# A change to a kernel

A Trainium2 kernel in raw Bass. Each change is traced through the code before it is run; then its result is given, and at the end why.

## The inputs

From the reference program:

~~~python
D_MODEL = 2048
BATCH = 1
SEQ = 256
DEPTH = 1
DEC_BATCH = 8
DEC_SEQ = 4
PAST_LEN = 2048
PAGE_SIZE = 128
MIX_WIDTH = D_MODEL
GLA_WIDTH = MIX_WIDTH // 2
GLA_HEADS = 4
GLA_DV = GLA_WIDTH // GLA_HEADS
GLA_DK = GLA_DV // 2
GLA_GATE_RANK = 16
GLA_TAU = 16.0
GLA_CHUNK = 16
MOBA_WIDTH = MIX_WIDTH - GLA_WIDTH
MOBA_HEADS = 8
MOBA_DH = MOBA_WIDTH // MOBA_HEADS
MOBA_BLOCK = 256
MOBA_TOPK = 3
MOBA_QBLOCK = 16
PEER_HEADS = 8
PEER_NKEYS = 128
PEER_EXPERTS = PEER_NKEYS * PEER_NKEYS
PEER_TOPK = 16
PEER_QDIM = 128
PEER_TOKEN_BLOCK = 128
PLE_DIM = 256
RMS_EPS = 1e-6
IN_WIDTHS = (GLA_HEADS * GLA_DK, GLA_HEADS * GLA_DK, GLA_WIDTH, GLA_WIDTH, GLA_GATE_RANK,
             MOBA_WIDTH, MOBA_WIDTH, MOBA_WIDTH)
IN_TOTAL = sum(IN_WIDTHS)
kernel_name = 'hymba_gla_moba_peer_decode_step'
_drawn_inputs = setup_inputs
def setup_inputs(seed: int = 0) -> dict:
    key = jax.random.key(seed)
    ks = jax.random.split(key, 24)
    n_pages = PAST_LEN // PAGE_SIZE
    n_used = DEC_BATCH * n_pages
    n_phys = n_used + (n_used + 3) // 4
    D = D_MODEL
    gla_k = GLA_HEADS * GLA_DK
    def nrm(k, shape, s=1.0):
        return s * jax.random.normal(k, shape, jnp.float32)
    return {
        'x_prompt': nrm(ks[0], (BATCH, SEQ, D)),
        'x_sample': nrm(ks[1], (DEC_BATCH, DEC_SEQ, D)),
        'cache_k': nrm(ks[2], (DEPTH, n_phys, PAGE_SIZE, MOBA_HEADS, MOBA_DH)),
        'cache_v': nrm(ks[3], (DEPTH, n_phys, PAGE_SIZE, MOBA_HEADS, MOBA_DH)),
        'state_gla': nrm(ks[4], (DEPTH, DEC_BATCH, GLA_HEADS, GLA_DK, GLA_DV)),
        'page_table': jax.random.permutation(ks[5], n_phys)[:n_used].reshape(DEC_BATCH, n_pages).astype(jnp.int32),
        'p_prompt': nrm(ks[6], (DEPTH, BATCH, SEQ, PLE_DIM)),
        'p_sample': nrm(ks[7], (DEPTH, DEC_BATCH, DEC_SEQ, PLE_DIM)),
        'g_mix': 1.0 + nrm(ks[8], (DEPTH, D), 0.1),
        'w_in': nrm(ks[9], (DEPTH, D, IN_TOTAL), D ** -0.5),
        'w_gate_up': nrm(ks[10], (DEPTH, GLA_GATE_RANK, gla_k), GLA_GATE_RANK ** -0.5),
        'b_gate': nrm(ks[11], (DEPTH, gla_k), 0.1),
        'g_gla_out': 1.0 + nrm(ks[12], (DEPTH, GLA_DV), 0.1),
        'w_out': nrm(ks[13], (DEPTH, MIX_WIDTH, D), MIX_WIDTH ** -0.5),
        'g_ffn': 1.0 + nrm(ks[14], (DEPTH, D), 0.1),
        'w_peer_q': nrm(ks[15], (DEPTH, D, PEER_HEADS * PEER_QDIM), D ** -0.5),
        'peer_sub_keys': nrm(ks[16], (DEPTH, PEER_HEADS, 2, PEER_NKEYS, PEER_QDIM // 2), (PEER_QDIM // 2) ** -0.5),
        'peer_u': nrm(ks[17], (DEPTH, PEER_EXPERTS, D), D ** -0.5),
        'peer_v': nrm(ks[18], (DEPTH, PEER_EXPERTS, D), PEER_HEADS ** -0.5),
        'w_ple_gate': nrm(ks[19], (DEPTH, D, D), D ** -0.5),
        'w_ple_proj': nrm(ks[20], (DEPTH, PLE_DIM, D), PLE_DIM ** -0.5),
        'g_final': 1.0 + nrm(ks[21], (D,), 0.1),
    }
def setup_inputs(seed=0):
    import zlib
    import numpy as np
    out = dict(_drawn_inputs(seed))
    spreads = {}
    factors = {}
    for name, (base, spread) in spreads.items():
        noise = np.random.default_rng([zlib.crc32(name.encode()), seed]).standard_normal(out[name].shape)
        drawn = base * np.exp(spread * noise) if base else spread * noise
        out[name] = __import__('jax').numpy.asarray(drawn.astype(out[name].dtype))
    for name, factor in factors.items():
        out[name] = (out[name] * factor).astype(out[name].dtype)
    return out
~~~

## The kernel

This version passes the check below. Parts that the changes do not touch are left out, as marked.

~~~python
from contextlib import ExitStack
import numpy as np
import concourse.bass as bass
from concourse import mybir
F32 = mybir.dt.float32
I32 = mybir.dt.int32
U32 = mybir.dt.uint32
ALU = mybir.AluOpType
ACT = mybir.ActivationFunctionType
AX = mybir.AxisListType
P = 128
D = 2048
KT = D // P
T = 256
DB, TQ = 8, 4
TS = DB * TQ
N = T + TS
PAST, PAGE = 2048, 128
NPG = PAST // PAGE
NBLK = PAST // 256
GH, GDK, GDV = 4, 128, 256
MH, DH = 8, 128
RANK = 16
PH, PK, PKEYS = 8, 16, 128
NEXP = PKEYS * PKEYS
HK = PH * PK
PLE = 256
EPS = 1e-6
NEG = -1e30
LOW = -3e38
SCALE = float(DH) ** -0.5
QG, KG, RG, VG, VM, QM, KM = 0, 4, 8, 16, 24, 32, 40
OT = VG
NIN = 48
NMO = 24
GT3 = (NIN - NMO) // DB
NOUT, NPQ, NPLE = 16, 8, 16
SLOTS = 4
WT = KT * P
WS = WT + KT * RANK
UNITS = 8
NU = 2 * P + TS
LAG = 20
UR, VR = 7, 5
EVEN = 2 * P - LAG
ROWS_AFTER = (0, 0, 0, 0, 0, 0, 0, 0, 3, 3, 3, 3, 3, 3, 3, 3)
GATE_ORDER = (3, 7, 11, 15, 14, 0, 1, 2, 4, 5, 6, 8, 9, 10, 12, 13)
TRANSIENT = 5
EMB_AT = (176, 184, 192, 200, 208, 244, 248, 252, 254)
LEVELS = (1, 2, 3, 4, 5, 6, 7)
NCONST = 12
class Link:
    def __init__(self, eng, sem):
        self.eng, self.sem, self.n, self.turn, self.per = eng, sem, 0, None, 0
    def count(self):
        return self.n if self.turn is None else self.turn * self.per + self.n
    def __call__(self, ins):
        self.n += 1
        ins.then_inc(self.sem, 1)
        self.eng.wait_ge(self.sem, self.count())
    def enter(self, turn, per):
        self.turn, self.per, self.first = turn, per, self.n
    def leave(self, turns):
        assert self.n - self.first == self.per, (self.n - self.first, self.per)
        self.n = self.first + turns * self.per
        self.turn = None
def program(nc, A, O):
    ctx = ExitStack()
    with ctx:
        def sb(name, shape, dt=F32):
            return ctx.enter_context(nc.sbuf_tensor(name, shape, dt))
        def sem(name):
            return ctx.enter_context(nc.semaphore(name))
        xT = sb("xT", [P, KT, N])
        aT = sb("aT", [P, KT, N])
        wring = sb("wring", [P, SLOTS, WS])
        big = sb("big", [P, 28160])
        ident = sb("ident", [P, P])
        ones = sb("ones", [P, P])
        masks = sb("masks", [P, len(LEVELS), P])
        subk = sb("subk", [P, PH, PKEYS])
        states = sb("states", [P, 3, GH * GDV])
        rstd = sb("rstd", [P, N])
        gmix = sb("gmix", [P, KT])
        gffn = sb("gffn", [P, KT])
        gfin = sb("gfin", [P, KT])
        ggla = sb("ggla", [P, 2])
        bgate = sb("bgate", [P, GH])
        pages = sb("pages", [1, DB * NPG], I32)
        small = sb("small", [P, 64])
        ebend = sb("ebend", [P, GH, DB])
        qe = sb("qe", [P, GH, TS])
        tokb = sb("tokb", [TS, DB])
        fold = sb("fold", [P, TS])
        proj = big[:, 0:NIN * N].rearrange("p (j n) -> p j n", n=N)
        vnat = big[:, NIN * N:NIN * N + 3 * D].rearrange("p (t c) -> p t c", c=D)
        kring = big[:, NIN * N + 3 * D:NIN * N + 3 * D + 8 * 1024].rearrange("p (g h k) -> p g h k", g=8, h=MH)
        vring = ([wring[:, SLOTS - 1, j * 1024:(j + 1) * 1024] for j in range(2)] + [states[:, j, :] for j in (1, 2)] +
                 [vnat[:, t, 0:1024] for t in range(3)] + [subk[:, :, :].rearrange("p h k -> p (h k)")])
        flatx = xT[:, :, :].rearrange("p k n -> p (k n)")
        flata = aT[:, :, :].rearrange("p k n -> p (k n)")
        chunk = [r[:, i * GH * N:(i + 1) * GH * N].rearrange("p (h n) -> p h n", n=N)
                 for r in (flatx, flata) for i in range(4)]
        cumb, dist_e, eq, ek, qs, ks = chunk[0:6]
        osq = flatx[:, 0:8 * N].rearrange("p (j n) -> p j n", n=N)
        st = states[:, :, :].rearrange("p s c -> p (s c)")
        gatt, gatt_s, gatt_top = st[:, 0:1024], st[0:TS, 1024:1152], st[:, 1152:1664]
        gtmp, gtmp_s = st[:, 1664:2688], st[0:TS, 2688:2816]
        gsp = st[:, 1024:2048]
        pdist = flata[:, 2304:2688]
        pbias = [flata[:, 2688 + i * 384:3072 + i * 384] for i in range(2)]
        pprob = [flata[:, 3456 + i * 384:3840 + i * 384] for i in range(2)]
        kflat = big[:, NIN * N + 3 * D:NIN * N + 3 * D + 8 * 1024]
        gstate = [kflat[:, i * 1024:(i + 1) * 1024] for i in range(2)]
        vb = [kflat[0:TS, (2 + i) * 1024:(3 + i) * 1024] for i in range(2)]
        kend = kflat[:, 4096:4096 + 3 * 512].rearrange("p (t c) -> p t c", c=512)
        kendT = kflat[:, 5632:5632 + GH * N].rearrange("p (h n) -> p h n", n=N)
        pprobT = [kflat[:, 6784 + i * 384:7168 + i * 384] for i in range(2)]
        late = flatx[:, GH * N:]
        sbias, sprob, sprobT, so = (late[:, a:b] for a, b in ((0, 512), (512, 1024), (1024, 1536), (1536, 2560)))
        sown = late[0:TS, 2560:2560 + DB * TS].rearrange("p (b k) -> p b k", k=TS)
        sownp, sownT = late[0:TS, 2816:2848], late[0:TS, 2848:2880]
        rows = late[:, 2880:3072]
        rowpair = [rows[:, i * TS:(i + 1) * TS] for i in range(2)]
        rowof = [rows[:, (2 + i) * TS:(3 + i) * TS] for i in range(4)]
        torows = late[0:TS, 3072:3072 + 3 * P]
# ... lines 127 to 187 left out
        passing = [late0, st[:, 0:D], late1]
        homes = [passing[p % 3] for p in range(8)] + [uring[(NU - UR + i) % UR] for i in range(UR)] + [cnat[:, 2, :]]
        again = [vring2[(NU - VR + i) % VR] for i in range(VR)]
        assert len(homes) == KT and len(again) == TRANSIENT
        home_of = {j: (again + homes[TRANSIENT:])[p] for p, j in enumerate(GATE_ORDER)}
# ... lines 193 to 207 left out
        ps = ctx.enter_context(nc.psum_tensor("ps", [P, 8, 512], F32))
        epsc = small[:, 20:21]
        def sems(text):
            return [sem(n) for n in text.split()]
# ... lines 212 to 241 left out
        u_in = [sem(f"u_in{k}") for k in range(UR)]
        vt_in = [sem(f"vt_in{k}") for k in range(VR)]
        top_done, exp_done, late_idx, u_read, gelu_done, coef_done = sems("top_done exp_done late_idx u_read gelu_done coef_done")
        diag_set, pe_units, yn_out, yt_mm, yt_out = sems("diag_set pe_units yn_out yt_mm yt_out")
# ... lines 246 to 255 left out
        HS_OUT, HST_MM, HST_OUT, GATES_MM, GATES_OUT, HS_NEW, HS_SQ, SS_MM, SS_OUT, YS_READY = range(1, 11)
        block = ctx.enter_context(nc.Block())
        TT = [(0, P), (P, P), (T, TS)]
        NG = NPG // 4
        W_OUT, W_PQ = NMO // SLOTS, (NMO + NOUT) // SLOTS
        n_pages = A["kT"].shape[0]
        tile_of = lambda j: min(j // P, 2)
        turns = NU // UNITS
        heads = 2 * PH
        tops = [0, 1]
        for i in range(1, heads):
            tops += [i + 1] * (i + 1 < heads) + [heads + i - 1] * (i <= PH)
        exps = []
        for i in range(heads):
            exps += [i] + [heads + i - 2] * (2 <= i <= PH + 1)
        def then_plain(eng):
            eng.sem_inc(waits_over, 1)
        @block.sync
        def _(sp):
# ... lines 275 to 281 left out
            def weights(turn, width, src, first):
                for k in range(SLOTS):
                    sp.wait_ge(w_slots_free, (turn + first) * SLOTS + k + 1)
                    sp.dma_start(wring[:, k, 0:width], src[bass.ds(turn * SLOTS + k, 1), :, :]
                                 .rearrange("a p w -> p (a w)")).then_inc(w_in[k], 16)
            def k_pages(b, *groups):
                for g in groups:
                    sp.wait_ge(k_free, b * NG + g + 1)
                    for pg in range(4):
                        page = sp.value_load(pages[0:1, bass.ds(b * NPG + g * 4 + pg, 1)], min_val=0, max_val=n_pages - 1)
                        sp.dma_start(kring[:, (g % 2) * 4 + pg, :, :].rearrange("p h k -> p (h k)"),
                                     A["kT"][bass.ds(page, 1), :, :].rearrange("a p c -> p (a c)")).then_inc(k_in[g % 2], 16)
            def v_pages(b, *pairs):
                for g in pairs:
                    sp.wait_ge(v_free, b * 2 * NG + g + 1)
                    for pg in range(2):
                        page = sp.value_load(pages[0:1, bass.ds(b * NPG + g * 2 + pg, 1)], min_val=0, max_val=n_pages - 1)
                        sp.dma_start(vring[(g % 4) * 2 + pg],
                                     A["v"][bass.ds(page, 1), :, :].rearrange("a p c -> p (a c)")).then_inc(v_in[g % 4], 16)
            def gla_weights(b, j):
                sp.wait_ge(gproj_free, b * GT3 + j + 1)
                sp.dma_start(wring[:, j, 0:WT], A["w_in"][bass.ds(b * GT3 + j, 1), :, :]
                             .rearrange("a p w -> p (a w)")).then_inc(gproj_in[j], 16)
# ... lines 305 to 366 left out
                    sp.wait_ge(gs_out, 1)
                    sp.dma_start(O["s_prompt"], gsp).then_inc(kv_stored, 16)
            sp.dma_start(pleT, A["pleT"]).then_inc(ple_in, 16)
            sp.wait_ge(top_done, tops.index(heads + PH - 1) + 1)
            for k in range(2):
                sp.dma_start(pnat[k], A["w_pp"][:, k, :]).then_inc(ple_in, 16)
            sp.dma_start(gfins, A["g_fins"]).then_inc(ple_in, 16)
            sp.dma_start(alike2, A["alike"]).then_inc(ple_in, 16)
            for p in range(NPLE):
                if p == 0:
                    sp.wait_ge(emb_mm, len(EMB_AT))
                if p == 2:
                    sp.wait_ge(yt_mm, 2)
                if 3 <= p < 8:
                    sp.wait_ge(tile_mm, p - 2)
                if 8 <= p < 8 + UR:
                    sp.wait_ge(u_read, NU - UR + (p - 8) + 1)
                if p == 8 + UR:
                    sp.wait_ge(u_read, NU)
                sp.dma_start(homes[p], A["w_ple"][GATE_ORDER[p], :, :]).then_inc(wple_in[p][0], 16)
            for p in range(TRANSIENT):
                sp.wait_ge(pe_units, NU - VR + p + 1)
                sp.dma_start(again[p], A["w_ple"][GATE_ORDER[p], :, :]).then_inc(again_in[p], 16)
            for q in range(4):
                sp.wait_ge(y_ready, 4 * q + 4)
                sp.dma_start(O["y"][:, :, 512 * q:512 * q + 512], embt[:, :, 512 * q:512 * q + 512]).then_inc(stored, 16)
            sp.wait_ge(sample_step, YS_READY)
            sp.dma_start(O["y_s"], hs).then_inc(stored, 16)
            sp.wait_ge(stored, 80)
        @block.gpsimd
        def _(pool):
            pool.memset(ones[:, :], 1.0).then_inc(ones_set, 1)
            def state_load(b, par):
                pool.dma_start(gstate[par], A["s0"][bass.ds(b, 1), :, :].rearrange("a p c -> p (a c)")).then_inc(state_in[par], 16)
            def state_store(b, par):
                pool.wait_ge(state_new, b + 1)
                then_plain(pool)
                pool.dma_start(O["s_new"][bass.ds(b, 1), :, :].rearrange("a p c -> p (a c)"), gstate[par]).then_inc(state_out, 16)
                pool.wait_ge(state_out, (b + 1) * 16)
                then_plain(pool)
            pool.wait_ge(sot_mm, DB)
            state_load(0, 0)
            state_load(1, 1)
            with pool.Fori(0, DB // 2 - 1) as i:
                for par in range(2):
                    state_store(2 * i + par, par)
                    state_load(2 * i + 2 + par, par)
            for par in range(2):
                state_store(DB - 2 + par, par)
            pool.memset(small[:, 21:22], 0.0).then_inc(states_gone, 1)
            def gather_u(j):
                if j < 2 * P and j % PK == 0:
                    pool.wait_ge(top_done, tops.index(j // PK) + 1)
                if j == 2 * P:
                    pool.wait_ge(late_idx, 1)
                if j >= UR:
                    pool.wait_ge(u_read, j - UR + 1)
                then_plain(pool)
                pool.indirect_dma_start(uring[j % UR], None, A["u"],
                                        bass.IndirectOffsetOnAxis(ap=eidx[:, j:j + 1], axis=0)).then_inc(u_in[j % UR], 16)
            def gather_v(j):
                before = j - VR
                if before >= 0:
                    pool.wait_ge(pe_units, before + 1)
                then_plain(pool)
                pool.indirect_dma_start(vring2[j % VR], None, A["vt"],
                                        bass.IndirectOffsetOnAxis(ap=eidx[:, j:j + 1], axis=0)).then_inc(vt_in[j % VR], 16)
            for j in range(LAG):
                gather_u(j)
            for j in range(EVEN):
                if j == 1:
                    pool.wait_ge(query_mm, NPQ)
                if j == 3:
                    pool.wait_ge(cn_mm, 12)
                gather_u(j + LAG)
                gather_v(j)
            for j in range(EVEN, 2 * P):
                gather_v(j)
                if (j - EVEN) % 2:
                    gather_u(2 * P + (j - EVEN) // 2)
            for j in range(2 * P + LAG // 2, NU):
                gather_u(j)
            for j in range(2 * P, NU):
                gather_v(j)
        @block.scalar
        def _(act):
            own = Link(act, act_own)
            for q in range(4):
                act.dma_start(xT[:, 4 * q:4 * q + 4, :], A["xT"][:, 4 * q:4 * q + 4, :]).then_inc(x_in[q], 16)
            def root(n):
                act.wait_ge(sum_sq, n)
                act.activation(rstd[:, :], ps[:, 7, 0:N], ACT.Sqrt, bias=epsc, scale=1.0 / D).then_inc(roots, 1)
            def copy_out(i, first, dst):
                for k in range(SLOTS):
                    act.wait_ge(w_slots_free, (i + first) * SLOTS + k + 1 + SLOTS)
                    act.activation(dst[:, bass.ds(i * SLOTS + k, 1), :].rearrange("p a n -> p (a n)"), ps[:, k, 0:N],
                                   ACT.Copy).then_inc(banks_free, 1)
            def values_out(q0):
                for t, (lo, n) in enumerate(TT):
                    for q in range(2):
                        m = 6 * (q0 == 0) + 2 * t + q
                        act.wait_ge(vt_done, m + 1)
                        act.activation(vnat[0:n, t, (q0 + q) * 512:(q0 + q + 1) * 512], ps[0:n, m % 4, :], ACT.Copy).then_inc(vt_out, 1)
            act.wait_ge(eps_set, 1)
            for q in range(4):
                act.wait_ge(x_in[q], 16)
                act.activation(sq1[:, 4 * q:4 * q + 4, :], xT[:, 4 * q:4 * q + 4, :], ACT.Square).then_inc(squares, 1)
            root(1)
            act.wait_ge(z_done, 1)
            act.activation(zT, ps[0:RANK, 6, 0:N], ACT.Copy).then_inc(z_out, 1)
            act.wait_ge(const_in, 16 * NCONST)
            act.wait_ge(gate_mm, 1)
            for h in range(GH):
                act.activation(eq[:, h, :], ps[:, 4 + h, 0:N],
                               ACT.Identity, bias=bgate[:, h:h + 1]).then_inc(gate_out, 1)
            act.wait_ge(gate_out, GH)
            own(act.activation(ek, eq, ACT.Abs))
            own(act.activation(ek, ek, ACT.Exp, scale=-1.0))
            act.activation(ek, ek, ACT.Ln, bias=1.0).then_inc(loga_ln, 1)
            with act.Fori(0, NMO // SLOTS) as i:
                copy_out(i, 0, proj[:, NIN - NMO:NIN, :])
            values_out(2)
            def gla_out(b, j):
                act.wait_ge(gproj_free, b * GT3 + j + 1 + GT3)
                act.activation(proj[:, bass.ds(b * GT3 + j, 1), :].rearrange("p a n -> p (a n)"), ps[:, 3, 0:N], ACT.Copy).then_inc(gbank_free, 1)
            with act.Fori(0, DB) as b:
                gla_out(b, 0)
                act.wait_ge(sc_out, b + 1)
                act.activation(sprob, sprob, ACT.Exp, bias=small[:, 16:17], accum_out=small[:, 17:18]).then_inc(sx_done, 1)
                act.activation(sownp, sownp, ACT.Exp, bias=small[0:TS, 16:17], accum_out=small[0:TS, 19:20]).then_inc(sx_done, 1)
                gla_out(b, 1)
                act.wait_ge(pT_mm, b + 1)
                act.activation(sprobT, ps[:, 4, :], ACT.Copy).then_inc(pT_out, 1)
                act.activation(sownT, ps[0:TS, 5, 0:TS], ACT.Copy).then_inc(pT_out, 1)
                gla_out(b, 2)
                act.wait_ge(pv_done, b + 1)
                act.wait_ge(rden_done, b + 1)
                act.activation(so[:, 0:512], ps[:, 6, :], ACT.Copy, scale=small[:, 18:19]).then_inc(so_out, 1)
                act.activation(so[:, 512:1024], ps[:, 7, :], ACT.Copy, scale=small[:, 18:19]).then_inc(so_out, 1)
            values_out(0)
            act.activation(proj[:, RG:RG + 8, :], proj[:, RG:RG + 8, :], ACT.Silu).then_inc(silu_done, 1)
            act.wait_ge(kend_in, 1)
            act.activation(kendT, kendT, ACT.Exp).then_inc(kexp_out, 1)
            act.activation(qe[:, :, :], cumb[:, :, T:N], ACT.Exp).then_inc(kexp_out, 1)
            act.activation(ebend[:, :, :], cumb[:, :, T + TQ - 1:N:TQ], ACT.Exp).then_inc(kexp_out, 1)
            def decays(m):
                n = N if m < 2 else T
                act.wait_ge(exps_in, m + 1)
                act.activation(eq[:, :, 0:n], dist_e[:, :, 0:n], ACT.Relu, scale=-1.0)
                own(act.activation(ek[:, :, 0:n], dist_e[:, :, 0:n], ACT.Relu))
                act.activation(eq[:, :, 0:n], eq[:, :, 0:n], ACT.Exp, scale=-1.0)
                act.activation(ek[:, :, 0:n], ek[:, :, 0:n], ACT.Exp, scale=-1.0).then_inc(exps_out, 1)
            def prompt_exps(h):
                s = h % 2
                if h >= 2:
                    act.wait_ge(pq_s, h - 1)
                act.activation(pbias[s], pdist, ACT.Copy, scale=2.0 ** (-8.0 * (h + 1) / MH)).then_inc(pb_done, 1)
                act.wait_ge(pq_s, h + 1)
                for q, (lo, n) in enumerate(((0, P), (P, 2 * P))):
                    act.activation(pprob[s][:, lo:lo + n], pprob[s][:, lo:lo + n], ACT.Exp, bias=small[:, 4 * s + q:4 * s + q + 1],
                                   accum_out=small[:, 8 + 4 * s + q:9 + 4 * s + q]).then_inc(pe_done, 1)
            def prompt_copies(h):
                act.wait_ge(pt_mm, h + 1)
                act.activation(pprobT[h % 2], ps[:, 7, 0:384], ACT.Copy).then_inc(pt_out, 1)
                act.wait_ge(po_mm, h + 1)
                act.activation(proj[:, OT + 8 + h, 0:T], ps[:, 7, 0:T], ACT.Copy).then_inc(po_out, 1)
# ... lines 533 to 553 left out
            def query_copied(h):
                act.wait_ge(query_mm, h + 1)
                act.activation(qpT[:, h, :], ps[:, h % 2, 0:N], ACT.Copy).then_inc(query_out, 1)
            def scores_copied(h):
                act.wait_ge(score_mm, h + 1)
                for hf in range(2):
                    act.activation(scores01[:, h, :, hf, :], ps[:, 2 + 2 * (h % 2) + hf, 0:2 * P].rearrange("p (t k) -> p t k", k=P),
                                   ACT.Copy).then_inc(score_out, 1)
            def turned(t):
                for q in range(4):
                    act.wait_ge(cn_mm, 4 * t + q + 1)
                    act.activation(cnat[:, t, q * 512:(q + 1) * 512], ps[:, 4 + q, :], ACT.Copy).then_inc(cn_out, 1)
            def exponentials(head):
                c = slice(head * PK, (head + 1) * PK)
                act.wait_ge(top_done, tops.index(head) + 1)
                act.activation(weight[:, c], topv[:, c], ACT.Exp, bias=negm[:, head:head + 1],
                               accum_out=rsum[:, head:head + 1]).then_inc(exp_done, 1)
            def gelu(turn_):
                c = slice(turn_ * UNITS, (turn_ + 1) * UNITS)
                act.wait_ge(u_read, (turn_ + 1) * UNITS)
                act.activation(ghid[:, c], hid[:, c], ACT.Gelu).then_inc(gelu_done, 1)
            query_copied(0)
            scores_copied(0)
            turned(0)
            for h in range(1, NPQ):
                query_copied(h)
                if h >= 2:
                    scores_copied(h - 1)
                if h == 3:
                    exponentials(0)
                if h == 6:
                    gelu(0)
            scores_copied(NPQ - 1)
            turned(1)
            act.wait_ge(states_gone, 1)
            act.wait_ge(kv_stored, 16 * 5)
            for q in range(4):
                act.wait_ge(score_mm, PH + q + 1)
                act.activation(scores2[:, q // 2, 4 * (q % 2):4 * (q % 2) + 4].rearrange("p a k -> p (a k)"), ps[:, q, :], ACT.Copy).then_inc(score_out, 1)
            turned(2)
            def embedding_out(m):
                act.wait_ge(emb_mm, m + 1)
                if m < 4:
                    act.activation(cnat[:, 0, m * 512:(m + 1) * 512], ps[:, 1 + m % 3, :], ACT.Copy).then_inc(emb_out, 1)
                elif m == 4:
                    act.activation(embs, ps[:, 1 + m % 3, :], ACT.Copy).then_inc(emb_out, 1)
                else:
                    act.wait_ge(u_read, 2 * P)
                    act.activation(cnat[:, 1, (m - 5) * 512:(m - 4) * 512], ps[:, 1 + m % 3, :], ACT.Copy).then_inc(emb_out, 1)
            def diagonals(a, b):
                for j in range(a, b):
                    act.wait_ge(coef_done, j // UNITS + 1)
                    if j >= 4:
                        act.wait_ge(pe_units, j - 3)
                    token, n = (ident, P) if j < 2 * P else (fold, TS)
                    act.activation(diag[:, j % 4, 0:n], token[:, :], ACT.Copy, scale=coef[:, j:j + 1]).then_inc(diag_set, 1)
                    if j - 2 in EMB_AT[:-1]:
                        embedding_out(EMB_AT.index(j - 2))
            def natural_out(t):
                act.wait_ge(pe_units, (t + 1) * P)
                for c in range(4):
                    act.activation(ynat[t][:, c * 512:(c + 1) * 512], ps[:, 4 * t + c, :], ACT.Copy).then_inc(yn_out, 1)
            def square(j):
                act.wait_ge(el_done, j + 1)
                if j >= 2:
                    act.wait_ge(sq_summed, j - 1)
                act.activation(pairs(sqr[j % 2]), emb[:, GATE_ORDER[j], :, :], ACT.Square).then_inc(sqr_done, 1)
            for turn_ in range(2 * heads):
                if turn_ >= 2:
                    diagonals((turn_ - 2) * UNITS, (turn_ - 1) * UNITS)
                    if turn_ - 2 == P // UNITS:
                        natural_out(0)
                if turn_ % 2 == 0 and turn_ > 0:
                    exponentials(turn_ // 2)
                if turn_ % 2 and 2 <= turn_ // 2 <= PH + 1:
                    exponentials(heads + turn_ // 2 - 2)
                if turn_:
                    gelu(turn_)
            diagonals(2 * P - 2 * UNITS, 2 * P)
            embedding_out(len(EMB_AT) - 1)
            natural_out(1)
            gelu(2 * heads)
            done = 2 * P
            for j in range(NPLE):
                diagonals(done, done + ROWS_AFTER[j])
                done += ROWS_AFTER[j]
                act.wait_ge(tile_mm, j + 1)
                if j >= 2:
                    act.wait_ge(gate_done, j - 1)
                act.activation(gate[j % 2], ps[:, 4 + j % 4, 0:T], ACT.Sigmoid).then_inc(sig_done, 1)
                if j:
                    square(j - 1)
                if j in (0, 3, 6):
                    gelu(2 * heads + 1 + j // 3)
            square(NPLE - 1)
            act.wait_ge(ssq_mm, 1)
            act.activation(rstd[:, 0:T], ps[:, 3, 0:T], ACT.Sqrt, bias=epsc, scale=1.0 / D).then_inc(roots, 1)
            diagonals(done, NU)
            act.wait_ge(pe_units, NU)
            act.wait_ge(u_read, NU)
            act.activation(hs, ps[:, 0, :], ACT.Copy).then_inc(sample_step, 1)
            act.wait_ge(sample_step, HST_MM)
            act.activation(hsT, ps[:, 1, :], ACT.Copy).then_inc(sample_step, 1)
            act.wait_ge(sample_step, GATES_MM)
            act.activation(gates, ps[:, 2, :], ACT.Sigmoid).then_inc(sample_step, 1)
            act.wait_ge(sample_step, HS_NEW)
            act.activation(junk, hs, ACT.Square, accum_out=ssum).then_inc(sample_step, 1)
            act.wait_ge(sample_step, SS_MM)
            act.activation(ssum, ps[:, 1, 0:1], ACT.Sqrt, bias=epsc, scale=1.0 / D).then_inc(sample_step, 1)
        @block.tensor
        def _(pe):
            for s_, n in ((w_slots_free, SLOTS), (banks_free, SLOTS), (k_free, 2), (v_free, 4), (sot_out, 1),
                          (gproj_free, GT3), (gbank_free, 1)):
                pe.sem_inc(s_, n)
            def sum_squares(n):
                pe.wait_ge(sq_added, n)
                pe.matmul(ps[:, 7, 0:N], ones[:, :], rstd[:, :], start=True, stop=True).then_inc(sum_sq, 1)
            def tiles(i, first, rhs, normed_first=None):
                for k in range(SLOTS):
                    pe.wait_ge(w_in[k], (i + first + 1) * 16)
                    pe.wait_ge(banks_free, (i + first) * SLOTS + k + 1)
                    for kt in range(KT):
                        if k == 0 and normed_first is not None:
                            pe.wait_ge(normed, normed_first + kt + 1)
                        mm = pe.matmul(ps[:, k, 0:N], wring[:, k, kt * P:(kt + 1) * P], rhs[:, kt, :],
                                       start=(kt == 0), stop=(kt == KT - 1))
                    mm.then_inc(w_slots_free, 1)
            pe.wait_ge(ones_set, 1)
            sum_squares(1)
            pe.wait_ge(const_in, 16 * NCONST)
            for kt in range(KT):
                pe.wait_ge(normed, kt + 1)
                mm = pe.matmul(ps[0:RANK, 6, 0:N], wz[:, kt, :], aT[:, kt, :], start=(kt == 0), stop=(kt == KT - 1))
            mm.then_inc(z_done, 1)
            pe.wait_ge(z_out, 1)
            for h in range(GH):
                mm = pe.matmul(ps[:, 4 + h, 0:N], wgu[:, h * P:(h + 1) * P], zT, start=True, stop=True)
            mm.then_inc(gate_mm, 1)
            with pe.Fori(0, NMO // SLOTS) as i:
                tiles(i, 0, aT)
            def turn_values(q0):
                for t, (lo, n) in enumerate(TT):
                    for q in range(2):
                        m = 6 * (q0 == 0) + 2 * t + q
                        if m >= 4:
                            pe.wait_ge(vt_out, m - 3)
                        for f in range(4):
                            mm = pe.transpose(ps[0:n, m % 4, f * P:(f + 1) * P], proj[:, VG + 4 * (q0 + q) + f, lo:lo + n], ident[:, :])
                        mm.then_inc(vt_done, 1)
            pe.wait_ge(banks_free, SLOTS + NMO)
            turn_values(2)
            pe.wait_ge(vt_out, 6)
            def pages_scores(b, g):
                if g == 0:
                    pe.wait_ge(qp_done, b + 1)
                pe.wait_ge(k_in[g % 2], (b * 2 + g // 2 + 1) * 64)
                for h in range(MH):
                    for j in range(4):
                        mm = pe.matmul(ps[j * TS:(j + 1) * TS, 0, g * PAGE:(g + 1) * PAGE], qpad[:, h * TS:(h + 1) * TS],
                                       kring[:, (g % 2) * 4 + j, h, :], start=(h == 0), stop=(h == MH - 1), tile_position=(0, j * TS))
                mm.then_inc(k_free, 1)
                if g == NG - 1:
                    for h in range(MH):
                        mm = pe.matmul(ps[0:TS, 1, 0:TS], qpad[:, h * TS:(h + 1) * TS], proj[:, KM + h, T:N], start=(h == 0), stop=(h == MH - 1))
                    mm.then_inc(qk_done, 1)
            def block_sums(b):
                pe.wait_ge(psum_in, b + 1)
                for a in range(2):
                    mm = pe.matmul(ps[0:TS, 2, a:NBLK:2], rowpair[a], psum8[:, 0:NG], start=True, stop=True)
                mm.then_inc(bsum_mm, 1)
            def masks_back(b):
                pe.wait_ge(sel_in, b + 1)
                for a in range(2):
                    mm = pe.matmul(ps[:, 2, 0:NG], torows[:, a * P:(a + 1) * P], s8[:, 40 + a:48:2], start=(a == 0), stop=(a == 1))
                mm.then_inc(sel_mm, 1)
            def row_maxima(b):
                pe.wait_ge(max_in, b + 1)
                for j in range(4):
                    mm = pe.matmul(ps[0:TS, 2, j:j + 1], rowof[j], psum8[:, 4:5], start=True, stop=True)
                mm.then_inc(max_mm, 1)
            def maximum_back(b):
                pe.wait_ge(top_in, b + 1)
                pe.matmul(ps[:, 2, 0:1], torows[:, 2 * P:3 * P], s8[:, 48:49], start=True, stop=True).then_inc(top_mm, 1)
            def turn(b):
                pe.wait_ge(sx_done, 2 * b + 2)
                then_plain(pe)
                for g in range(NG):
                    pe.transpose(ps[:, 4, g * P:(g + 1) * P], sprob[:, g * PAGE:(g + 1) * PAGE], ident[:, :])
                pe.transpose(ps[0:TS, 5, 0:TS], sownp, ident[0:TS, 0:TS]).then_inc(pT_mm, 1)
                pe.matmul(ps[:, 2, 0:1], alike, small[:, 17:18], start=True, stop=False)
                pe.matmul(ps[:, 2, 0:1], torows[:, 2 * P:3 * P], small[0:TS, 19:20], start=False, stop=True).then_inc(den_mm, 1)
            def gla_tile(b, j, second):
                if not second:
                    pe.wait_ge(gproj_in[j], (b + 1) * 16)
                    pe.wait_ge(gbank_free, b * GT3 + j + 1)
                for kt in range(KT // 2 * second, KT // 2 * (1 + second)):
                    mm = pe.matmul(ps[:, 3, 0:N], wring[:, j, kt * P:(kt + 1) * P], aT[:, kt, :],
                                   start=(kt == 0), stop=(kt == KT - 1))
                if second:
                    mm.then_inc(gproj_free, 1)
# ... lines 754 to 771 left out
            def own_heads(b):
                pe.wait_ge(so_out, 2 * b + 2)
                pe.wait_ge(sot_out, b + 1)
                for h in range(MH):
                    mm = pe.matmul(ps[:, 1, TS + h * TQ:TS + (h + 1) * TQ], so[:, h * DH:(h + 1) * DH], fold[:, h * TQ:(h + 1) * TQ], start=True, stop=True)
                mm.then_inc(sot_mm, 1)
            def request(b, heads=True, following=2):
                gla_tile(b, 0, 0)
                if following > 0:
# ... lines 781 to 789 left out
                maximum_back(b)
                if heads:
                    own_heads(b - 1)
                gla_tile(b, 1, 1)
                turn(b)
                gla_tile(b, 2, 0)
                def early(b):
                    if following > 1:
                        pages_scores(b + 2, 0)
                    if following > 0:
                        block_sums(b + 1)
# ... lines 801 to 804 left out
            block_sums(0)
            request(0, heads=False)
            with pe.Fori(1, DB - 2) as b:
                request(b)
# ... lines 809 to 841 left out
            def prompt_scores(h):
                if h:
                    pe.wait_ge(pq_s, h)
                pe.matmul(ps[:, 6, 0:P], proj[:, QM + h, 0:P], proj[:, KM + h, 0:P], start=True, stop=True)
                pe.matmul(ps[:, 6, P:3 * P], proj[:, QM + h, P:T], proj[:, KM + h, 0:T], start=True, stop=True).then_inc(pq_mm, 1)
# ... lines 847 to 894 left out
            def out_half(k, half):
                for kt in range(8 * half, 8 * half + 8):
                    if not half:
                        pe.wait_ge(og_done, kt + 1)
                    mm = pe.matmul(ps[:, k, 0:N], wring[:, k, kt * P:(kt + 1) * P], proj[:, OT + kt, :], start=(kt == 8), stop=(kt == 7))
                if not half:
                    mm.then_inc(w_slots_free, 1)
# ... lines 902 to 995 left out
            def back(t):
                pe.wait_ge(yn_out, 4 * t + 4)
                for kt in range(KT):
                    mm = pe.transpose(ps[:, 4 * t + kt // 4, (kt % 4) * P:(kt % 4 + 1) * P], ynat[t][:, kt * P:(kt + 1) * P], ident[:, :])
                mm.then_inc(yt_mm, 1)
            def prompt_rows(a, b):
                for j in range(a, b):
                    t = j // P
                    pe.wait_ge(diag_set, j + 1)
                    pe.wait_ge(vt_in[j % VR], (j // VR + 1) * 16)
                    for c in range(4):
                        mm = pe.matmul(ps[:, 4 * t + c, :], diag[:, j % 4, :], vring2[j % VR][:, c * 512:(c + 1) * 512],
                                       start=(j % P == 0), stop=(j % P == P - 1), skip_group_check=True)
                    mm.then_inc(pe_units, 1)
            def sample_residual():
                pe.wait_ge(yt_out, 1)
                for f in range(4):
                    for c in range(4):
                        pe.matmul(ps[c * TS:(c + 1) * TS, 0, f * P:(f + 1) * P], xT[:, 4 * c + f, T:N], ident[:, :],
                                  start=(f == 0), stop=False, tile_position=(0, c * TS), skip_group_check=True)
            def sample_rows(a, b):
                for j in range(a, b):
                    pe.wait_ge(diag_set, j + 1)
                    pe.wait_ge(vt_in[j % VR], (j // VR + 1) * 16)
                    for c in range(4):
                        mm = pe.matmul(ps[c * TS:(c + 1) * TS, 0, :], diag[:, j % 4, 0:TS], vring2[j % VR][:, c * 512:(c + 1) * 512],
                                       start=False, stop=(j == NU - 1), tile_position=(0, c * TS), skip_group_check=True)
                    mm.then_inc(pe_units, 1)
            def gate_tile(j):
                pe.wait_ge(*wple_in[j])
                if j >= 4:
                    pe.wait_ge(sig_done, j - 3)
                for kt in range(KT):
                    mm = pe.matmul(ps[:, 4 + j % 4, 0:T], homes[j][:, kt * P:(kt + 1) * P], xT[:, kt, 0:T], start=(kt == 0), stop=(kt == KT - 1))
                mm.then_inc(tile_mm, 1)
# ... lines 1031 to 1041 left out
            done = 2 * P
            for j in range(NPLE):
                gate_tile(j)
                sample_rows(done, done + ROWS_AFTER[j])
                done += ROWS_AFTER[j]
            pe.wait_ge(sq_summed, NPLE)
            pe.matmul(ps[:, 3, 0:T], ones[:, :], sqa, start=True, stop=True).then_inc(ssq_mm, 1)
            sample_rows(done, NU)
            pe.wait_ge(sample_step, HS_OUT)
            for f in range(4):
# ... lines 1052 to 1067 left out
        def _(dve):
            own = Link(dve, dve_own)
            dve.memset(epsc, EPS).then_inc(eps_set, 1)
            def normalise(n, src, dst, gain, then):
                dve.wait_ge(roots, n)
                own(dve.reciprocal(rstd[:, :], rstd[:, :]))
                for kt in range(KT):
                    dve.scalar_tensor_tensor(out=dst[:, kt, :], in0=src[:, kt, :], scalar=gain[:, kt:kt + 1],
                                             in1=rstd[:, :], op0=ALU.mult, op1=ALU.mult).then_inc(then, 1)
            def add_square(x_):
                own(dve.tensor_tensor(sqt, x_, x_, ALU.mult))
                own(dve.tensor_tensor(rstd[:, :], rstd[:, :], sqt, ALU.add))
# ... lines 1080 to 1109 left out
            def queries(b):
                dve.tensor_copy(qpad.rearrange("p (h x) -> p h x", x=TS + TQ)[:, :, 0:TQ],
                                proj[:, QM:QM + MH, bass.ds(T + b * TQ, TQ)]).then_inc(qp_done, 1)
# ... lines 1113 to 1145 left out
            def heads_out(b):
                dve.wait_ge(sot_mm, b + 1)
                dve.tensor_copy(proj[:, OT + 8:OT + 16, bass.ds(T + b * TQ, TQ)],
                                ps[:, 1, TS:2 * TS].rearrange("p (h t) -> p h t", t=TQ)).then_inc(sot_out, 1)
# ... lines 1150 to 1168 left out
            def distances(m):
                B = 2 << m
                n = N if m < 2 else T
                blocks = lambda a: a.rearrange("p (c x) -> p c x", x=B)
                for h in range(GH):
                    src = blocks(cumb[:, h, 0:n])
                    ins = dve.tensor_tensor(blocks(dist_e[:, h, 0:n]), src, src[:, :, B // 2 - 1:B // 2].broadcast_to([P, n // B, B]), ALU.subtract)
                ins.then_inc(exps_in, 1)
            def decayed(m):
                n = N if m < 2 else T
                dve.wait_ge(exps_out, m + 1)
                dve.tensor_tensor(qs[:, :, 0:n], proj[:, QG:QG + 4, 0:n], eq[:, :, 0:n], ALU.mult)
                dve.tensor_tensor(ks[:, :, 0:n], proj[:, KG:KG + 4, 0:n], ek[:, :, 0:n], ALU.mult).then_inc(lev_in, 1)
                dve.wait_ge(lev_in, m + 2)
# ... lines 1183 to 1201 left out
            def own_values(b):
                dve.tensor_scalar(vb[b % 2], vnat[0:TS, 2, 0:1024], tokb[:, b:b + 1], None, ALU.mult).then_inc(vb_done, 1)
            def request_state(b):
                dve.wait_ge(state_mm, b + 1)
                dve.tensor_copy(proj[:, OT:OT + 8, T + b * TQ:T + (b + 1) * TQ], ps[:, 3, 0:8 * TQ].rearrange("p (j t) -> p j t", t=TQ))
                for h in range(GH):
                    s_ = gstate[b % 2][:, h * GDV:(h + 1) * GDV]
                    ins = dve.scalar_tensor_tensor(out=s_, in0=s_, scalar=ebend[:, h, b:b + 1],
                                                   in1=ps[:, 4 + h // 2, (h % 2) * GDV:(h % 2 + 1) * GDV], op0=ALU.mult, op1=ALU.add)
                ins.then_inc(state_new, 1)
# ... lines 1212 to 1220 left out
            def prompt_probabilities(h):
                s = h % 2
                dve.wait_ge(pe_done, 2 * h + 2)
                own(dve.reciprocal(small[:, 8 + 4 * s:10 + 4 * s], small[:, 8 + 4 * s:10 + 4 * s]))
                dve.tensor_scalar(pprob[s][:, 0:P], pprob[s][:, 0:P], small[:, 8 + 4 * s:9 + 4 * s], None, ALU.mult)
                dve.tensor_scalar(pprob[s][:, P:3 * P], pprob[s][:, P:3 * P], small[:, 9 + 4 * s:10 + 4 * s], None, ALU.mult).then_inc(pp_done, 1)
# ... lines 1227 to 1294 left out
            def top_lists(head):
                scores = scores01[:, head % PH, head // PH] if head < heads else scores2[:, :, head - heads]
                own(dve.tensor_copy(two, scores))
                then_plain(dve)
                top16([two[:, s] for s in range(2)], [half[:, s] for s in range(2)], [halfi[:, s] for s in range(2)])
                own(dve.tensor_copy(halff, halfi))
# ... lines 1301 to 1322 left out
            def weights_of(head):
                c = slice(head * PK, (head + 1) * PK)
                dve.wait_ge(exp_done, exps.index(head) + 1)
                own(dve.reciprocal(rsum[:, head:head + 1], rsum[:, head:head + 1]))
                own(dve.tensor_scalar(weight[:, c], weight[:, c], rsum[:, head:head + 1], None, ALU.mult))
            def coefficients(turn_):
                c = slice(turn_ * UNITS, (turn_ + 1) * UNITS)
                dve.wait_ge(gelu_done, turn_ + 1)
                dve.tensor_tensor(coef[:, c], weight[:, c], ghid[:, c], ALU.mult).then_inc(coef_done, 1)
            def dots(a, b):
                for j in range(a, b):
                    dve.wait_ge(u_in[j % UR], (j // UR + 1) * 16)
                    if j:
                        dve.wait_ge(u_read, j)
                    dve.tensor_tensor_reduce(prod, uring[j % UR], cnat[:, tile_of(j), :], 1.0, 0.0, ALU.mult, ALU.add,
                                             hid[:, j:j + 1]).then_inc(u_read, 1)
            def quarters(x):
                for g in range(1, 4):
                    part = slice(TS * g, TS * g + TS)
                    ins = dve.tensor_copy(x[part, 2 * P:2 * P + TS], x[part, 2 * P + TS * g:2 * P + TS * g + TS])
                return ins
            def add_back(t):
                lo, n = TT[t]
                dve.wait_ge(yt_mm, t + 1)
                for q in range(4):
                    x_ = xT[:, 4 * q:4 * q + 4, lo:lo + n]
                    ins = dve.tensor_tensor(x_, x_, ps[:, 4 * (t % 2) + q, :].rearrange("p (k n) -> p k n", n=P)[:, :, 0:n], ALU.add)
                ins.then_inc(yt_out, 1)
            dve.wait_ge(score_out, 2)
            top_lists(0)
            top_pairs(0)
            dve.wait_ge(cn_out, 4)
            for i in range(heads):
                j0 = i * PK
                more, rest = i + 1 < heads, 1 <= i <= PH
                if i + 1 < PH:
                    dve.wait_ge(score_out, 2 * i + 4)
                dots(j0, j0 + 2)
                if more:
                    top_lists(i + 1)
                dots(j0 + 2, j0 + 6)
                if more:
                    top_pairs(i + 1)
                if i:
                    coefficients(2 * i - 1)
                weights_of(i)
                dots(j0 + 6, j0 + 10)
                if rest:
                    dve.wait_ge(score_out, 2 * PH + 4)
                    top_lists(heads + i - 1)
                coefficients(2 * i)
                dots(j0 + 10, j0 + 14)
                if rest:
                    top_pairs(heads + i - 1)
                if 2 <= i <= PH + 1:
                    weights_of(heads + i - 2)
                if i == PH + 1:
                    dve.wait_ge(top_done, len(tops) - (heads - 2 - i))
                    quarters(eidx).then_inc(late_idx, 1)
                    own(quarters(weight))
                    add_back(0)
                dots(j0 + 14, j0 + 16)
            def gated(j):
                e_ = emb[:, GATE_ORDER[j], :, :]
                if j == 0:
                    dve.wait_ge(emb_out, len(EMB_AT))
                dve.wait_ge(sig_done, j + 1)
                dve.tensor_tensor(e_, e_, pairs(gate[j % 2]), ALU.mult).then_inc(gate_done, 1)
                dve.wait_ge(gate_done, j + 1)
                dve.tensor_tensor(e_, e_, pairs(xT[:, GATE_ORDER[j], 0:T]), ALU.add).then_inc(el_done, 1)
                if j:
                    square_added(j - 1)
            def square_added(j):
                dve.wait_ge(sqr_done, j + 1)
                if j == 0:
                    dve.tensor_copy(sqa, sqr[0]).then_inc(sq_summed, 1)
                else:
                    dve.wait_ge(sq_summed, j)
                    dve.tensor_tensor(sqa, sqa, sqr[j % 2], ALU.add).then_inc(sq_summed, 1)
            coefficients(2 * heads - 1)
            dots(2 * P, 2 * P + 8)
            add_back(1)
            coefficients(2 * heads)
            dots(2 * P + 8, 2 * P + 16)
            gated(0)
            coefficients(2 * heads + 1)
            dots(2 * P + 16, 2 * P + 19)
            gated(1)
            dots(2 * P + 19, 2 * P + 22)
            gated(2)
            dots(2 * P + 22, 2 * P + 24)
            gated(3)
            coefficients(2 * heads + 2)
            dots(2 * P + 24, 2 * P + 27)
            gated(4)
            dots(2 * P + 27, 2 * P + 30)
            gated(5)
            dots(2 * P + 30, NU)
            gated(6)
            coefficients(2 * heads + 3)
            for j in range(7, NPLE):
                gated(j)
            square_added(NPLE - 1)
            dve.wait_ge(roots, 3)
            own(dve.reciprocal(rstd[:, 0:T], rstd[:, 0:T]))
            for j in range(NPLE):
                dve.scalar_tensor_tensor(out=emb[:, j, :, :], in0=emb[:, j, :, :], scalar=gfin[:, j:j + 1], in1=pairs(rstd[:, 0:T]),
                                         op0=ALU.mult, op1=ALU.mult).then_inc(y_ready, 1)
            dve.wait_ge(sample_step, HST_MM)
            dve.wait_ge(sample_step, GATES_OUT)
            own(dve.tensor_tensor(gates, gates, embs, ALU.mult))
            dve.tensor_tensor(hs, hs, gates, ALU.add).then_inc(sample_step, 1)
            dve.wait_ge(sample_step, SS_OUT)
            own(dve.reciprocal(ssum, ssum))
            dve.scalar_tensor_tensor(out=hs, in0=hs, scalar=ssum, in1=gfins, op0=ALU.mult, op1=ALU.mult).then_inc(sample_step, 1)
def _weight_tiles(w):
    r, c = w.shape
    return w.reshape(r // P, P, c // P, P).transpose(2, 1, 0, 3).reshape(c // P, P, -1)
def _features(x):
    return x.T.reshape(-1, P, x.shape[0]).transpose(1, 0, 2)
def _constants():
    s, t = np.arange(P)[:, None], np.arange(P)[None, :]
    masks = [((s >> m) == (t >> m)) & ((s >> (m - 1)) % 2 == 0) & ((t >> (m - 1)) % 2 == 1) for m in LEVELS]
    q, k = np.arange(P)[:, None], np.arange(T)[None, :]
    dist = [np.where(q + P * i >= k, k - q - P * i, NEG) for i in range(2)]
    slope = 2.0 ** (-8.0 * np.arange(1, MH + 1) / MH)
    row_slope, row_q = np.repeat(slope, TQ)[:, None], np.tile(np.arange(TQ), MH)[:, None]
    past = (row_slope * (np.arange(PAST)[None, :] - PAST - row_q)).reshape(TS, NPG // 4, 4, PAGE).transpose(2, 0, 1, 3).reshape(P, -1)
    row = np.arange(P)[:, None]
    of_query = row % TS == np.arange(TS)
    pair = [of_query & (row // 64 == a) for a in range(2)]
    page = [of_query & (row // TS == j) for j in range(4)]
    tok = np.arange(TS)
    own = [np.where((tok // TQ == b) & (tok % TQ <= row_q), row_slope * (tok % TQ - row_q), NEG) for b in range(DB)]
    f = lambda a: np.ascontiguousarray(a, dtype=np.float32)
    return {
        "ident": f(np.eye(P)),
        "masks": f(np.stack(masks, 1)),
        "pdist": f(np.concatenate([dist[0][:, 0:P], dist[1]], 1)),
        "sbias": f(past),
        "sown": f(np.stack(own, 1)),
        "rows": f(np.concatenate(pair + page, 1)),
        "torows": f(np.concatenate([pair[0].T, pair[1].T, of_query.T], 1)),
        "alike": f(row % TS == row.T % TS),
        "tokb": f(tok[:, None] // TQ == np.arange(DB)),
        "fold": f(np.arange(P)[:, None] % TS == tok),
    }
def kernel(**inputs):
    import concourse.bacc as bacc
    from concourse.bass_utils import run_bass_kernel_spmd
    x = {k: np.asarray(v) for k, v in inputs.items()}
    w_in = x["w_in"][0]
    c = np.cumsum([0, 512, 512, 1024, 1024, RANK, 1024, 1024, 1024])
    col = lambda i: w_in[:, c[i]:c[i + 1]]
    gain = lambda g: g.reshape(-1, P).T
    tokens = np.concatenate([x["x_prompt"].reshape(T, D), x["x_sample"].reshape(TS, D)])
    ple = np.concatenate([x["p_prompt"].reshape(T, PLE), x["p_sample"].reshape(TS, PLE)])
    arrays = {
        "xT": _features(tokens),
        "pleT": _features(ple),
        "w_in": _weight_tiles(np.concatenate([col(0), col(1), col(3), col(2), col(7), col(5), col(6)], 1)),
        "w_z": col(4).reshape(KT, P, RANK).transpose(1, 0, 2),
        "w_gu": x["w_gate_up"][0],
        "b_gate": gain(x["b_gate"][0]),
        "g_mix": gain(x["g_mix"][0]),
        "g_ffn": gain(x["g_ffn"][0]),
        "g_fin": gain(x["g_final"]),
        "g_gla": gain(x["g_gla_out"][0]),
        "w_out": _weight_tiles(x["w_out"][0]),
        "w_pq": _weight_tiles(x["w_peer_q"][0]),
        "w_ple": _weight_tiles(x["w_ple_gate"][0]),
        "w_plen": x["w_ple_gate"][0].reshape(KT, P, D),
        "g_fins": np.repeat(x["g_final"].reshape(4, 1, 512), TS, axis=1).reshape(P, 512),
        "w_pp": x["w_ple_proj"][0].reshape(PLE // P, P, D).transpose(1, 0, 2),
        "subk": x["peer_sub_keys"][0].transpose(1, 3, 0, 2).reshape(P, PH, PKEYS),
        "u": x["peer_u"][0],
        "vt": x["peer_v"][0],
        "kT": x["cache_k"][0].transpose(0, 3, 2, 1).reshape(-1, DH, MH * PAGE),
        "v": x["cache_v"][0].reshape(-1, PAGE, MH * DH),
        "pages": x["page_table"].reshape(1, DB * NPG),
        "s0": x["state_gla"][0].transpose(0, 2, 1, 3).reshape(DB, GDK, GH * GDV),
# ... lines 1504 to 1508 left out
    A = {k[3:]: nc.dram_tensor(k, v.shape, mybir.dt.from_np(v.dtype), kind="ExternalInput").ap() for k, v in arrays.items()}
    O = {k: nc.dram_tensor("out_" + k, list(v), F32, kind="ExternalOutput").ap() for k, v in outs.items()}
# ... lines 1511 to 1521 left out
~~~

## The check

Each version is built for the chip and then run in the instruction-level simulator with its race detector on. The run must end, and the outputs must be finite and agree with the reference within bounds. A version can fail by a data race, a semaphore race, a deadlock, NaN or inf, wrong values, a read of memory that it has not written, or a refusal by the build. The simulator fills memory that was never written with NaN and refuses most reads of bytes that still belong to an earlier tile.

## Change 1, to the kernel above

~~~diff
--- before.py
+++ after.py
@@ -43,7 +43,7 @@
 LAG = 20
 UR, VR = 7, 5
 EVEN = 2 * P - LAG
-ROWS_AFTER = (0, 0, 0, 0, 0, 0, 0, 0, 3, 3, 3, 3, 3, 3, 3, 3)
+ROWS_AFTER = (0, 0, 0, 1, 1, 1, 1, 1, 0, 0, 3, 4, 4, 4, 4, 4)
 GATE_ORDER = (3, 7, 11, 15, 14, 0, 1, 2, 4, 5, 6, 8, 9, 10, 12, 13)
 TRANSIENT = 5
 EMB_AT = (176, 184, 192, 200, 208, 244, 248, 252, 254)
@@ -444,9 +444,12 @@
                 gather_v(j)
                 if (j - EVEN) % 2:
                     gather_u(2 * P + (j - EVEN) // 2)
-            for j in range(2 * P + LAG // 2, NU):
+            for j in range(VR):
+                gather_u(2 * P + LAG // 2 + j)
+                gather_v(2 * P + j)
+            for j in range(2 * P + LAG // 2 + VR, NU):
                 gather_u(j)
-            for j in range(2 * P, NU):
+            for j in range(2 * P + VR, NU):
                 gather_v(j)
         @block.scalar
         def _(act):
@@ -643,8 +646,8 @@
                 act.activation(gate[j % 2], ps[:, 4 + j % 4, 0:T], ACT.Sigmoid).then_inc(sig_done, 1)
                 if j:
                     square(j - 1)
-                if j in (0, 3, 6):
-                    gelu(2 * heads + 1 + j // 3)
+                if j in (0, 3, 8):
+                    gelu(2 * heads + 1 + (j + 1) // 3)
             square(NPLE - 1)
             act.wait_ge(ssq_mm, 1)
             act.activation(rstd[:, 0:T], ps[:, 3, 0:T], ACT.Sqrt, bias=epsc, scale=1.0 / D).then_inc(roots, 1)
@@ -1419,8 +1422,9 @@
             gated(5)
             dots(2 * P + 30, NU)
             gated(6)
+            gated(7)
             coefficients(2 * heads + 3)
-            for j in range(7, NPLE):
+            for j in range(8, NPLE):
                 gated(j)
             square_added(NPLE - 1)
             dve.wait_ge(roots, 3)
~~~

### Trace

1. The hunks, in order.
 - `ROWS_AFTER`: redistributes the sample rows (units 256 and up) over the 16 gate tiles. It touches ACT `diagonals`, PE `sample_rows`, `diag_set`, `pe_units`, the `diag` ring, `vring2`, and bank 0.
 - Pool tail: interleaves `gather_u(266+j)` with `gather_v(256+j)` for j = 0..4, then the rest of u, then the rest of v. It touches `uring`, `vring2`, `eidx`, `u_in`, `vt_in`.
 - ACT gate loop: the `gelu` calls move from j = 0, 3, 6 to j = 0, 3, 8, with a new argument expression. It touches `hid`, `ghid`, `u_read`, `gelu_done`.
 - DVE: `gated(7)` is pulled ahead of `coefficients(2 * heads + 3)`. It touches `emb`, `gate`, `sig_done`, `gate_done`, `el_done`, `sqr_done`, `coef_done`.

2. Row counts. NU = 2*128 + 32 = 288. The new tuple sums to 5*1 + 3 + 5*4 = 28, the old one to 24. ACT and PE both start at `done = 2 * P` and add the same tuple. ACT closes with `diagonals(done, NU)` and PE with `sample_rows(done, NU)`, so 4 rows (284..287) replace 8 at the tail. Every unit is issued once on both sides. Rows 256..260 follow tiles 3..7, 261..263 tile 10, 264..267 tile 11, 268..271 tile 12, 272..275 tile 13, 276..279 tile 14, and 280..283 tile 15. The count closes.

3. First sample row. Could ACT at j = 3 ask too early for a coefficient? `act.wait_ge(coef_done, j // UNITS + 1)` with unit 256 gives 33. That comes from `coefficients(2 * heads)`, which waits `gelu_done` 33, from `gelu(2 * heads)` ahead of the ACT loop. DVE reaches it after `dots(2 * P, 2 * P + 8)` and `add_back(1)`, with no dependence on tile 3. The diag ring wait is `pe_units` 253, met by prompt rows. Closed.

4. Pool tail. j = 0: `gather_u(266)` waits `u_read` 260, then `gather_v(256)` waits `pe_units` 252. j = 2: u 268 waits 262, v 258 waits 254. j = 4: u 270 waits `u_read` 264, v 260 waits `pe_units` 256. Can this hold up the dots? Prompt rows need only gathers v 0..255 and diagonals up to 255, all earlier on Pool and ACT. Next, u 271..287 wait `u_read` 265..281, and v 261 waits `pe_units` 257.
 The slots still satisfy `vt_in[j % VR]` at `(j // VR + 1) * 16`, because each stream stays in ascending order. A slot is refilled only after its reader's `pe_units` or `u_read` count, so at most one gather per slot is in flight. The Trainium skill says two DMAs in flight on one semaphore can satisfy a wait early; the slot semaphores avoid this. Row 256 no longer needs all the u gathers to be issued first. Closed.

5. Homes. `homes[8]` waits `u_read` 282 and `homes[14]` waits 288. DVE completes unit 281 in `dots(2 * P + 24, 2 * P + 27)`, after `gated(3)`, and unit 287 before `gated(6)`. Tiles 8..14 can therefore load. `again[0]` waits `pe_units` 284, which would be reached at row 283 after tile 15. No cycle arises from this placement by itself.

6. The gelu calls, by number. `heads = 16`, so `2 * heads + 1` is 33. New expression: `gelu(2 * heads + 1 + (j + 1) // 3)`.
 - j = 0: 1 // 3 = 0, so gelu(33), as before.
 - j = 3: 4 // 3 = 1, so gelu(34), as before.
 - j = 8: 9 // 3 = 3, so gelu(36).
 The old call at j = 6 gave 33 + 2 = 35. Units 280..287 are turn 35, and turn 36 would be units 288..295, which do not exist.

7. Is the wait inside gelu(36) ever met? `act.wait_ge(u_read, (turn_ + 1) * UNITS)` gives 37 * 8 = 296. The increment is in `dots`, one per unit. Its calls cover 0..255 in the `heads` loop and then 256 up to `dots(2 * P + 30, NU)`, for 288 increments in total. The printed `act.wait_ge(u_read, NU)` and `sp.wait_ge(u_read, NU)` use 288 as the final count. The omitted DVE portions named do not include `dots`, and its own `dve.wait_ge(u_read, j)` counts one per unit. 296 is never reached.

8. Does ACT really arrive there? At j = 8 the diagonals are `(261, 261)`, empty. `tile_mm` 9 needs PE past row 260; its diagonal was issued at ACT j = 7, and its coefficient group is 33. `gate_done` 7 comes from `gated(6)`, which needs `sig_done` 7, given at j = 6. Then `square(7)` waits `el_done` 8, supplied by `gated(7)`.
 `gated(7)` needs `sig_done` 8 (ACT j = 7). Its `square_added(6)` needs `sqr_done` 7, from `square(6)`, also at j = 7. So the moved `gated(7)` is satisfiable and is needed ahead of the coefficient wait. ACT passes `square(7)` and stops in gelu(36).

9. The other engines. DVE next runs `coefficients(35)`, waiting `gelu_done` 36. Increments so far are gelu(0)..gelu(34), 35 in all, so DVE stops. PE does gate tiles 8, 9 and 10, then row 261 waits `diag_set` 262. Its diagonal comes at ACT j = 10, never reached, so PE stops. Pool waits on `pe_units` for later v gathers, and SP stops at `pe_units` 284. The kernel cannot end.

10. Could the operand fail before the wait? `hid[:, c]` and `ghid[:, c]` with c = 288:296 lie past the unit count. Their declarations are among the lines left out, as is the builder's treatment of such a slice. That might yield a refusal at build time, but nothing printed decides it.

11. Weighing. Row redistribution, gather interleave and the DVE move all close. The ACT index is wrong on every schedule: j = 8 gives turn 36 and a wait for 296 on a semaphore that ends at 288. The forecast is a hang, with a build refusal over the slice past the unit count as the lesser possibility.

Verdict before the run: it deadlocks (chance of passing: 3 in 100).

### Result

The version deadlocked.

~~~text
DeadlockException: Deadlock detected!
simulate(): machine quiescent with 9 timeline(s) still parked — deadlock:
  The program has branches, so an instruction said to be still to come may never run.
  Core 0: ACT is stuck at I-6253 (Activation, kernel.py:577): u_read (Sem222) is 288 and must be >= 296. Everything found on this core that adds to it has run; DVE I-15200 (ISA, kernel.py:1340) is the last in program order.
  Core 0: SP is stuck at I-1906 (DMACopy, kernel.py:389): pe_units (Sem226) is 261 and must be >= 284. PE I-10584 (Matmult, kernel.py:1024) would add 1, but comes 4 instructions after I-10580, where PE is stuck; 26 more instructions would add to it.
  Core 0: PL is stuck at I-4768 (EventSemaphore, just before kernel.py:432): pe_units (Sem226) is 261 and must be >= 262. PE I-10584 (Matmult, kernel.py:1024) would add 1, but comes 4 instructions after I-10580, where PE is stuck; 26 more instructions would add to it.
  Core 0: DVE is stuck at I-14465 (TensorTensor, kernel.py:1334): gelu_done (Sem223) is 35 and must be >= 36. ACT I-6253 (Activation, kernel.py:577) would add 1, but ACT is stuck at it.
  Core 0: PE is stuck at I-10580 (EventSemaphore, just before kernel.py:1024): diag_set (Sem225) is 261 and must be >= 262. ACT I-6262 (Activation, kernel.py:612) would add 1, but comes 7 instructions after I-6253, where ACT
~~~

## Trying a fix

Steps 6 and 7 found it: at `j = 8` the call is `gelu(36)`, so ACT needs `u_read` 296 where the message shows 288. DVE's missing `gelu_done` 36 follows. The repair must supply turn 35 at `j = 8`; no other printed `gelu` call slips.

~~~diff
--- before.py
+++ after.py
@@ -648,5 +648,5 @@
                     square(j - 1)
                 if j in (0, 3, 8):
-                    gelu(2 * heads + 1 + (j + 1) // 3)
+                    gelu(2 * heads + 1 + j // 3)
             square(NPLE - 1)
             act.wait_ge(ssq_mm, 1)
~~~

With `j // 3` the calls at 0, 3 and 8 give turns 33, 34 and 35. `gelu(35)` waits for 288, already reached, and raises `gelu_done` to 36 for `coefficients(35)`. DVE has passed `gated(7)` by then, so `square(7)` is served. The new risk is the tail the hang hid: rows 261 to 287, with four rows against four `diag` slots and late `vring2` refills. Their counts close; left-out lines remain a small doubt. Chance of passing: 92 in 100.

The patched version passed the check.

The run confirms that the index was the only fault the check met, and that the tail behind it completes; the patched version was not run on a chip. The patch cures the fault and gives up no part of the change. Putting 6 back for 8 in the list would also give turn 35, but would undo the later call. The rows, the interleave and `gated(7)` passed together, so none is proven alone.

## Why change 1 failed

A wait can end only if its semaphore can receive that many increments. In `gelu` the count comes from the turn number, and `dots` adds one per unit, so the last legal turn is `NU // UNITS - 1`, which is 35. Before the change, `j // 3` at 0, 3 and 6 gave consecutive turns ending exactly there.

A chip would hang too: by the code's own counts the semaphore cannot reach the value asked for, and the Trainium skill's page on debugging hangs lists unsatisfiable semaphore waits as a cause of hangs (not run).

The trace in hindsight. The forecast was right. Steps 6 and 7 decided it, and the stops of step 9 match the message. Step 10 rested on left-out declarations of `hid` and `ghid` and left a build refusal open; the result settles that the build and the simulator got as far as ACT's wait, so the slice was not refused first. The patched version keeps the new rows, the gather interleave and the moved `gated(7)`, which agrees with steps 2 to 5 and 8.

To carry over. When a call is moved to another loop index and its argument is computed from that index, evaluate the argument at every listed index and compare the resulting wait with the total number of increments its semaphore can receive.
